# Two transformer layers: attention mixers, each followed by routed experts

A Trainium2 kernel in Tile, and a series of changes to it. Each change is traced through the code, then its result is given.

`body` runs `build` twice: a dry pass records slot events, and a second pass emits the instructions, with `fits` replaying those events to decide how far weight chunks may be prefetched. `nc.sync` loads each chunk of up to 2048 columns in the order of `plan` into one of 26 single-buffer slots, and Tile places the waits between writers and readers. After each mixer, `MoE.run` walks over units of 128 slot rows: `gather` picks tokens by one-hot matmuls, `gate_up` and `down` multiply by expert weights into PSUM banks, and `scatter` adds the weighted rows into `acc`. The first layer packs four experts of 32 rows into a unit (8 units), and the second packs two experts of 64 rows (16 units). Tokens beyond an expert's capacity are handled by a runtime `tc.If` in `overflow`.

## The kernel

This version passes the check below. Parts that the changes do not touch are left out, as marked.

~~~python
import collections
import itertools
import math
from contextlib import ExitStack
import numpy as np
import concourse.bass as bass
import concourse.tile as tile
from concourse import mybir
from concourse._compat import with_exitstack
F32 = mybir.dt.float32
F32R = mybir.dt.float32r
BF = mybir.dt.bfloat16
I32 = mybir.dt.int32
U32 = mybir.dt.uint32
AF = mybir.ActivationFunctionType
OP = mybir.AluOpType
AX = mybir.AxisListType
PSUM = bass.MemoryType.PSUM
D = 1024
T = 256
NM = 16
TA = T + NM
EPS = 1e-6
NEG = -1e30
NSLOT = 26
SPARE = (5, 3, 3, 3, 3, 3, 3, 5), (0,), (2, 2, 2, 2, 2, 2, 2, 0), (0,)
CH = 2048
ZA = 416
CAP = {1: 32, 2: 64}
PAIRS = 4
# ... lines 31 to 53 left out
CONST_GROUPS = [["ident", "iota", "pslot", "eoff", "gid"], ["tri", "freq", "mpos", "before"],
                ["dist", "dec0", "dec1", "dec2", "dec3"], ["heads"]]
SMALL = [("qn", 2), ("kvn", 1), ("aon", 4), ("con", 4), ("cw", 12), ("pmn", 8), ("sub", 1),
         ("gn1", 8), ("an2", 8), ("gn2", 8), ("pf", 8), ("fin", 8), ("br1", 40), ("br2", 40)]
def _offsets(items):
    off, r = 0, {}
    for n, w in items:
        r[n] = (off, w)
        off += w
    return r, off
def layout(i):
    f = {k: np.asarray(v) for k, v in i.items()}
    g = lambda n: f[n][0]
    o = {}
    o["x"] = f["x"][0]
    o["meta"] = f["meta_tokens"]
    kt = lambda w: w.reshape(-1, 128, w.shape[1]).transpose(1, 0, 2)
    o["xt"] = kt(o["x"].T).reshape(128, 2, 1024).transpose(1, 0, 2)
    o["mt"] = kt(o["meta"].T).reshape(128, 128)
    w = g("w_in")
    o["wa"] = kt(w[:, :ZA]).reshape(128, 2, 4 * ZA).transpose(1, 0, 2)
    cv = kt(w[:, ZA:]).reshape(128, 8, 3, 4, 128)
    cv = cv.transpose(2, 3, 0, 1, 4)[[1, 2, 0]].reshape(3, 2, 2, 128, 1024)
    o["wc"] = cv.transpose(0, 1, 3, 2, 4).reshape(6, 128, CH)
    ukv = g("w_ukv").reshape(128, 8, 2, 64).transpose(0, 2, 1, 3).reshape(128, 1024)
    o["wuq"] = kt(g("w_uq")).reshape(128, -1)
    o["wukv"] = ukv
    o["wo"] = kt(g("w_out")).reshape(128, 4, CH).transpose(1, 0, 2)
    o["sgu"] = np.concatenate([kt(g("w_sh_gate")), kt(g("w_sh_up"))], 2).reshape(128, 2, CH).transpose(1, 0, 2)
    o["sd"] = kt(g("w_sh_down")).reshape(128, 2048)
    def experts(n, wg, wu, wd):
        x, fw = 128 // CAP[n], wg.shape[2]
        fc = CH // (x * 512)
        gu = np.concatenate([wg, wu], 2).reshape(32 // x, x, 8, 128, 2 * fw).transpose(0, 2, 3, 1, 4)
        dn = wd.reshape(32 // x, x, fw // (128 * fc), fc, 128, 2, 512).transpose(0, 5, 2, 4, 3, 1, 6)
        o[f"gu{n}"], o[f"dn{n}"] = gu.reshape(-1, 8, 128, CH), dn.reshape(-1, 4, 128, CH)
    experts(1, g("w_gate"), g("w_up"), g("w_down"))
    experts(2, g("expert_w_gate_2"), g("expert_w_up_2"), g("expert_w_down_2"))
    last = g("expert_w_down_2")[30:].reshape(2, 4, 128, 4, 256).transpose(3, 2, 1, 0, 4)
    o["dn2"] = np.concatenate([o["dn2"][:-1], last.reshape(1, 4, 128, CH)], 0)
    w = kt(g("w_in_2"))
    nat = lambda a: w[:, :, a:a + 512].reshape(128, 2, CH).transpose(1, 0, 2)
    tr = lambda a: w[:, :, a:a + 512].reshape(128, 8, 2, 2, 128).transpose(2, 0, 3, 1, 4).reshape(2, 128, CH)
    o["wi2"] = np.stack([nat(1024), tr(0), tr(512), nat(2560), tr(1536), nat(2048)])
    o["wo2"] = kt(g("w_out_2")).reshape(128, 4, CH).transpose(1, 0, 2)
    o["wr"] = np.stack([np.concatenate([kt(g(a)), np.zeros((128, 8, 4), np.float32), kt(g(b))], 2).reshape(128, 320)
                        for a, b in (("w_group_router", "w_expert_router"),
                                     ("router_group_w_2", "router_expert_w_2"))])
    o["pmg"] = g("post_mix_norm")
    col = lambda v, n: v.reshape(n, 128).T
    row = lambda v: np.broadcast_to(v.reshape(1, -1), (128, v.size))
    pad = np.full((128, 4), NEG, np.float32)
    sm = {
        "qn": col(g("q_norm"), 2), "kvn": col(g("kv_norm"), 1), "aon": col(g("attn_out_norm"), 4),
        "con": col(g("conv_out_norm"), 4), "cw": g("conv_w").reshape(3, 4, 128).transpose(2, 1, 0).reshape(128, 12),
        "pmn": col(g("pre_mix_norm"), 8), "sub": col(g("da_subln_g_2"), 1),
        "gn1": col(g("pre_ffn_norm"), 8), "gn2": col(g("ffn_norm_g_2"), 8),
        "an2": col(g("attn_norm_g_2"), 8), "pf": col(g("post_ffn_norm"), 8), "fin": col(f["final_norm_g_2"], 8),
        "br1": np.concatenate([row(g("b_group_router")), pad, row(g("b_expert_router"))], 1),
        "br2": np.concatenate([row(g("router_group_b_2")), pad, row(g("router_expert_b_2"))], 1),
    }
    o["lam"] = np.concatenate([row(g(f"da_lambda_{n}_2")) for n in ("q1", "k1", "q2", "k2")], 1)
    o["small"] = np.concatenate([sm[n] for n, _ in SMALL], 1)
    cs = _consts()
    for n, grp in enumerate(CONST_GROUPS):
# ... lines 119 to 124 left out
    def __call__(self, *args, **kwargs):
        return self
    def __getattr__(self, name):
        return self
    def __exit__(self, *args):
        return None
    __getitem__ = __gt__ = __add__ = __radd__ = __enter__ = __call__
def plan():
    def experts(n):
        units = CAP[n] // 4
        for p in range(units):
            early = n == 2 and p == units - 1
            if early:
                yield from ((f"dn{n}", p - 1, j) for j in range(4))
            yield from ((f"gu{n}", p, j) for j in range(8))
            if p and not early:
                yield from ((f"dn{n}", p - 1, j) for j in range(4))
            if n == 1 and p == 2:
                yield ("sd",)
        yield from ((f"dn{n}", units - 1, j) for j in range(4))
    yield from (("wa", 0), ("wa", 1), *[("wc", j) for j in range(4)], ("wuq",), ("wukv",), ("wc", 4), ("wc", 5))
    yield from (("wo", 2), ("wo", 3), ("wo", 0), ("wo", 1), ("pmg",), ("sgu", 0), ("sgu", 1))
    yield from experts(1)
    yield from (("wi2", i, j) for i in range(3) for j in range(2))
    yield ("c2",)
    yield from (("wi2", i, j) for i in range(3, 6) for j in range(2))
    yield from (("wo2", j) for j in range(4))
    yield from experts(2)
def steps(work, n=100, other=()):
    work, other = iter(work), iter(other)
    for _ in itertools.islice(work, n):
        next(other, None)
class Builder:
    def __init__(self, ctx, tc, a, out, trace=None):
        self.ctx, self.tc, self.nc, self.a, self.out = ctx, tc, tc.nc, a, out
        self.P = ctx.enter_context(tc.tile_pool(name="keep", bufs=1))
        self.S = ctx.enter_context(tc.tile_pool(name="slots", bufs=1))
        self.empty = collections.deque(range(NSLOT))
        self.held, self.ready, self.parts = {}, {}, collections.deque()
        self.loads = list(plan())
        self.order = {k: i for i, k in enumerate(self.loads)}
        self.loaded = 0
        self.trace, self.events, self.quiet, self.spare = trace, [], False, 0
        self.T = ctx.enter_context(tc.tile_pool(name="temps", bufs=2))
        self.ps = ctx.enter_context(tc.tile_pool(name="banks", bufs=8, space=PSUM))
        cs = {k: v.shape[1] for k, v in _consts().items()}
        self.coff = [_offsets([(k, cs[k]) for k in grp]) for grp in CONST_GROUPS]
        self.soff, self.sn = _offsets(SMALL)
    def phase(self, i, j=0):
        self.spare = SPARE[i][j]
    def note(self, *event):
        if not self.quiet:
            self.events.append((self.spare, *event))
    def take(self, shape, name, dt):
        if not self.trace:
            return Nothing()
        i = self.empty.popleft()
        t = self.S.tile(shape, dt, name=name, tag=f"s{i}")
        self.held[id(t)] = (i, t)
        return t
    def slot(self, shape, name, dt=F32):
        self.note("take")
        return self.take(shape, name, dt)
    def free(self, *tiles):
        for t in tiles:
            self.note("free")
            if self.trace:
                self.empty.append(self.held.pop(id(t))[0])
        self.ahead()
    def fits(self):
        e, n = len(self.empty) - 1, self.loaded + 1
        for spare, kind, *key in self.trace[len(self.events):]:
            if kind == "load":
                need = max(0, self.order[tuple(key)] + 1 - n)
                e, n = e - need, n + need
            else:
                e += 1 if kind == "free" else -1
            if e < spare:
                return False
        return True
    def ahead(self):
        if self.trace and not self.quiet:
            while self.empty and self.loaded < len(self.loads) and self.fits():
                self.load()
    def load(self):
        key = self.loads[self.loaded]
        self.loaded += 1
        t = self.ready[key] = self.take([128, CH], "chunk", F32)
        o = 0
        for ap in self.source(key):
            self.nc.sync.dma_start(t[:, o:o + ap.shape[-1]], ap)
            o += ap.shape[-1]
    def source(self, key):
        if key[0] == "pmg":
            r = self.a["pmg"]
            return [bass.AP(tensor=r.tensor, offset=r.offset, ap=[[0, 128], [1, D]]), self.a["wr"][0]]
        if key[0] == "wa":
            return [self.a["wa"][key[1]][:, e * 832:e * 832 + 832] for e in range(2)]
        if key == ("dn2", 15, 3):
            return [self.a["dn2"][15, 3][:, e * 1024:e * 1024 + 1024] for e in range(2)]
        ap = self.a[key[0]]
        for i in key[1:]:
            ap = ap[i]
        return [ap]
    def chunk(self, *key):
        self.note("load", *key)
        if not self.trace:
            return Nothing()
        while key not in self.ready:
            self.load()
        return self.ready.pop(key)
    def bank(self):
        return self.ps.tile([128, 512], F32, name="bank")
    def tmp(self, shape, name, dt=F32, bufs=1):
        return self.T.tile(shape, dt, name=name, bufs=bufs)
    def split(self, *keys):
        self.splits = collections.deque((key, e) for key in keys for e in range(2))
    def prepare(self, n=1, eng=None):
        for _ in range(min(n, len(self.splits))):
            key, e = self.splits.popleft()
            if e == 0:
                self.raw = self.chunk(*key)
            raw, w = self.raw[:, e * 1024:e * 1024 + 1024], self.slot([128, 2, CH // 2], "w", F32R)
            self.nc.scalar.activation(w[:, 0], raw, AF.Copy)
            (eng or (self.nc.vector, self.nc.gpsimd)[e]).tensor_tensor(w[:, 1], raw, w[:, 0].bitcast(F32),
                                                                      op=OP.subtract)
            if e:
                self.free(self.raw)
            self.parts.append(w)
    def part(self, ahead=1, eng=None):
        if not self.parts:
            self.prepare()
        w = self.parts.popleft()
        self.prepare(ahead, eng)
        return w
    def halve(self, p, gain, f, hi, lo):
        b = lambda x: x.rearrange("p (k t) -> p k t", t=128)
        self.nc.vector.tensor_tensor(f, b(p), gain[:, :, None].to_broadcast([128, 4, 128]), op=OP.mult)
        self.nc.scalar.activation(hi, f, AF.Copy)
        self.nc.vector.tensor_tensor(lo, f, hi.bitcast(F32), op=OP.subtract)
    def mm3(self, out, x, w, start, stop):
        PE = self.nc.tensor
        PE.matmul(out, x[0], w[0], start=start, stop=False)
        PE.matmul(out, x[0], w[1], start=False, stop=False)
        PE.matmul(out, x[1], w[0], start=False, stop=stop)
    def const(self, t, n, eng):
        offs, w = self.coff[n]
        if eng:
            eng.dma_start(t[:, :w], self.a[f"c{n}"])
        return {k: t[:, o:o + w] for k, (o, w) in offs.items()}
    def rsqrt(self, v, n):
        r = self.tmp([128, 8], "rs", bufs=4)[:, :n]
        self.nc.gpsimd.tensor_tensor(r, v, self.mhalf[:, :n], op=OP.pow)
        return r
    def rms(self, ss, n, width):
        v = self.tmp([128, 8], "ms", bufs=3)
        self.nc.vector.tensor_scalar(v[:, :n], ss, 1.0 / width, EPS, op0=OP.mult, op1=OP.add)
        return self.rsqrt(v[:, :n], n)
    def evac(self, n, out, in_):
        if n % 2:
            self.nc.vector.tensor_copy(out, in_)
        else:
            self.nc.scalar.activation(out, in_, AF.Copy)
    def setup(self):
        nc, P, a = self.nc, self.P, self.a
        self.onesb = P.tile([128, 128], BF, name="onesb")
        nc.gpsimd.memset(self.onesb, 1.0)
        self.h = P.tile([128, 2, D], F32, name="h")
        w = self.coff[0][1]
        c0 = P.tile([128, w + self.sn + 2], F32, name="const0")
        nc.scalar.dma_start(c0, a["c0"])
        self.meta = self.slot([NM, D], "meta")
        self.k = self.const(c0, 0, None)
        self.small, self.pos = c0[:, w:w + self.sn], c0[:, w + self.sn:].bitcast(I32)
        self.s = {k: self.small[:, o:o + w] for k, (o, w) in self.soff.items()}
        self.bef = P.tile([128, 128], BF, name="bef")
        self.ones = P.tile([128, 2], F32, name="ones")
        self.ehalf = P.tile([128, 32], BF, name="ehalf")
        self.GS = P.tile([128, 768], F32R, name="GS")
        self.mhalf = P.tile([128, 8], F32, name="mhalf")
        nc.gpsimd.memset(self.mhalf, -0.5)
        nc.scalar.activation(self.ones[:, 1:2], self.mhalf[:, 0:1], AF.Copy)
        self.warm(60)
    def warm(self, n):
        p = self.bank()
        for _ in range(n):
            self.nc.tensor.matmul(p[:, 0:128], self.onesb, self.onesb, start=True, stop=True)
    def late_setup(self, before):
        nc = self.nc
        nc.gpsimd.tensor_copy(self.bef, before)
        nc.gpsimd.tensor_scalar(self.ehalf, self.k["eoff"], 1.0 / 128, None, op0=OP.mult)
        nc.gpsimd.memset(self.ones, 1.0)
    def squares(self, ss, x, t, halves=(0, 1)):
        for e in halves:
            self.nc.scalar.activation(self.bank(), x[:, t, e * 512:e * 512 + 512], AF.Square,
                                      accum_out=ss[:, t, e:e + 1])
    def root(self, r, ss, t=slice(0, 2)):
        V = self.nc.vector
        V.tensor_scalar(ss[:, t, 2], ss[:, t, 0], 1.0 / D, EPS, op0=OP.mult, op1=OP.add)
        V.scalar_tensor_tensor(ss[:, t, 3], ss[:, t, 1], 1.0 / D, ss[:, t, 2], op0=OP.mult, op1=OP.add)
        self.nc.gpsimd.tensor_tensor(r[:, t], ss[:, t, 3], self.mhalf[:, t], op=OP.pow)
    def norms(self):
        return self.tmp([128, 2, 4], "nss", bufs=3), self.tmp([128, 2], "nr", bufs=3)
    def spread(self, p, r, n=128):
        self.nc.tensor.transpose(p, r.to_broadcast([n, 128]), self.k["ident"][:n, :n])
    def row(self, out, v):
        for e in range(2):
            p = self.bank()
            for k in range(4):
                self.spread(p[:, k * 128:k * 128 + 128], v[:, 4 * e + k:4 * e + k + 1])
            self.nc.scalar.activation(out[:, e * 512:e * 512 + 512], p, AF.Copy)
    def mixer1(self):
        nc, s = self.nc, self.s
        V, A, PE = nc.vector, nc.scalar, nc.tensor
# ... lines 339 to 341 left out
        off = [self.coff[1][1]]
        def sub(shape):
            n = int(np.prod(shape[1:]))
            v = gen[:shape[0], off[0]:off[0] + n]
# ... lines 346 to 491 left out
        rope(half(kr), half(kp), cos[:, :, None, :].to_broadcast([128, 3, 2, 16]),
             sin[:, :, None, :].to_broadcast([128, 3, 2, 16]), 3)
        def conv(i, done, then=(), between=()):
            for m in range(4):
                if m in then:
# ... lines 497 to 598 left out
        PP = [self.slot([128, 2048], "P"), self.slot([128, 2048], "P")]
        P4 = lambda t, e: PP[e][:, 576 * t:576 + 1088 * t].rearrange("p (j k) -> p j k", j=4)
        P = lambda t, j: P4(t, j // 4)[:, j % 4]
        def w_out(p, x, t, e, i, w):
            self.mm3(p[t, e], [x[:, s, i, t * 128:t * 128 + 128] for s in range(2)],
                     [w[:, s, e * 512:e * 512 + 512] for s in range(2)], i == 0, i == 3)
# ... lines 605 to 639 left out
        def feat_tot(sq, t):
            sl = slice(t * 128, t * 128 + 128)
            V.tensor_reduce(tot[:, sl], sq[:, :, sl].rearrange("p k t -> p t k"), axis=AX.X, op=OP.add)
# ... lines 643 to 663 left out
        def turn_m(t):
            p = bank()
            PE.transpose(p[:, 0:128], pm[t][0], id_)
            self.evac(1, pm[t][1], p[:, 0:128])
# ... lines 668 to 770 left out
        def after(e):
            if e < 0:
                for x in ("rows", "xs", "xn"):
                    m[x] = self.slot([128, 2, D], x)
                g, gain = m["rows"][:, 0], m["rows"][:, 1]
                self.row(gain, self.s["an2"])
                self.row(g, self.s["pf"])
                for t in range(2):
                    self.nc.gpsimd.tensor_tensor(m["xn"][:, t], self.h[:, t], gain, op=OP.mult)
                self.nc.gpsimd.tensor_tensor(gain, gain, g, op=OP.mult)
                return
            for t in range(2):
                self.squares(ss, moe.acc, t, (e,))
                if e == 0:
                    self.scaled(m, moe.acc, t, 0)
                    self.gained(m, moe.acc, t, 0)
        self.link = moe, m, ss, r
        return after
    def scaled(self, m, x, t, e):
        sl = slice(e * 512, e * 512 + 512)
        self.nc.vector.tensor_tensor(m["xs"][:, t, sl], x[:, t, sl], m["rows"][:, 1, sl], op=OP.mult)
    def gained(self, m, x, t, e):
        sl = slice(e * 512, e * 512 + 512)
        self.nc.gpsimd.tensor_tensor(x[:, t, sl], x[:, t, sl], m["rows"][:, 0, sl], op=OP.mult)
    def mixer2(self):
        nc, s = self.nc, self.s
        V, A, PE = nc.vector, nc.scalar, nc.tensor
# ... lines 798 to 804 left out
        def normed_h(t, e):
            sl = slice(e * 512, e * 512 + 512)
            V.scalar_tensor_tensor(xn[:, t, sl], xs[:, t, sl], r[:, t:t + 1], xn[:, t, sl], op0=OP.mult, op1=OP.add)
# ... lines 808 to 841 left out
        def zero(z):
            nc.gpsimd.memset(z[64:128, :, 0], 0.0)
            nc.gpsimd.memset(z[0:64, :, 1], 0.0)
# ... lines 845 to 848 left out
        def nat(out, f, between=None):
# ... lines 850 to 861 left out
            for t in range(2):
                A.activation(out[:, t], p[t], f, scale=r2[:, t:t + 1])
        def tra(done, eng=None):
            for m in range(4):
                w = self.part(1, eng if m > 1 else None)
# ... lines 867 to 881 left out
        def put_q(m, p):
            for e in range(2):
                hf = slice(64 * e, 64 * e + 64)
                V.scalar_tensor_tensor(qz[hf, m, e], p[hf], 0.125, rb[hf], op0=OP.mult, op1=OP.mult)
# ... lines 886 to 1004 left out
        def w_out(t, k, w, halves=(0, 1)):
            for e in halves:
                self.mm3(pw[t, e], [m[:, k, t * 128:t * 128 + 128] for m in mT],
                         [w[:, s, e * 512:e * 512 + 512] for s in range(2)], k == 0, k == 7)
# ... lines 1009 to 1021 left out
        def added(t, e):
            he = h[:, t, e * 512:e * 512 + 512]
            V.tensor_tensor(he, he, pw[t, e], op=OP.add)
            moe.squares(t, (e,))
        def ended(t, e):
            for k in range(4, 8):
                w_out(t, k, w[k], (e,))
            added(t, e)
# ... lines 1030 to 1063 left out
        def after(q):
            if q < 0:
                made["rows"], made["out"] = self.slot([128, D], "rows"), self.slot([128, 2, D], "out")
                self.row(made["rows"], self.s["fin"])
                return
            sl = slice(q * 256, q * 256 + 256)
            for t in range(2):
                self.nc.scalar.activation(self.bank()[:, 0:256], moe.acc[:, t, sl], AF.Square,
                                          accum_out=ss[:, t, q:q + 1])
                if q < 3:
                    self.nc.gpsimd.tensor_tensor(made["out"][:, t, sl], moe.acc[:, t, sl], made["rows"][:, sl],
                                                 op=OP.mult)
# ... lines 1076 to 1093 left out
class MoE:
    def __init__(self, b, n, wr=None):
# ... lines 1096 to 1110 left out
        self.pl = b.bank()
        self.pr = b.bank()
        self.ss, self.r = b.norms()
        self.lg = self.part(2, 40)
        self.mk, self.el, self.ov = (self.Wc[:, i * 64:i * 64 + 64].rearrange("p (t e) -> p t e", t=2)
                                     for i in range(3))
        self.M = self.part(2, 2, 32)
        self.rank = self.part(2, 32)
        self.g8 = self.part(2, 8)
        self.top = self.part(2, 8)
        self.gi = self.part(2, 8).bitcast(U32)
        self.idx = self.part(2, 8).bitcast(U32)
        self.Mb = self.part(2, 16).bitcast(BF)
        self.slot = self.part(2, 2)
        self.sgs = self.part(self.U, 2, 2)
        self.rs = self.part(2)
        self.G = [b.GS[:, 0:256 * i].rearrange("p (t s) -> p t s", t=2) for i in (1, 2)]
        self.pb = []
    def part(self, *shape):
        n = int(np.prod(shape))
        v = self.misc[:, self.off:self.off + n]
        self.off += n
        if len(shape) == 1:
            return v
        names = "abc"[:len(shape)]
        return v.rearrange(f"p ({' '.join(names)}) -> p {' '.join(names)}", **dict(zip(names[1:], shape[1:])))
    def squares(self, t, halves=(0, 1)):
        self.b.squares(self.ss, self.b.h, t, halves)
    def root(self, t):
        self.b.root(self.r, self.ss, slice(t, t + 1))
    def turn(self, t, halves=(0, 1)):
        b = self.b
        g = b.s[f"gn{self.n}"]
        for j in halves:
# ... lines 1145 to 1148 left out
            b.nc.vector.tensor_tensor(self.xT[:, 4 * j:4 * j + 4, t * 128:t * 128 + 128],
                                      p.rearrange("p (k t) -> p k t", t=128),
                                      g[:, 4 * j:4 * j + 4, None].to_broadcast([128, 4, 128]), op=OP.mult)
    def logits(self, t, done=True):
        b = self.b
        p = self.pl[:, t * 40:t * 40 + 40]
# ... lines 1155 to 1158 left out
    def logged(self, t):
        b, p = self.b, self.pl[:, t * 40:t * 40 + 40]
        b.nc.vector.scalar_tensor_tensor(self.lg[:, t], p, self.r[:, t:t + 1], b.s[f"br{self.n}"],
                                         op0=OP.mult, op1=OP.add)
# ... lines 1163 to 1175 left out
    def ranked(self, t):
        b, PE = self.b, self.b.nc.tensor
        R = self.pr[:, t * 32:t * 32 + 32]
# ... lines 1179 to 1215 left out
    def onehot(self, t, s, two=False):
        V, io = self.b.nc.vector, self.b.k["iota"]
        w = 128 + 128 * two
        io, E = io[:, 0:w], self.E[:, t * w:t * w + w]
        yield V.tensor_scalar(E, io, s[:, 0:1], None, op0=OP.is_equal)
        yield V.scalar_tensor_tensor(self.G[two][:, t], io, s[:, 1:2], E, op0=OP.is_equal, op1=OP.add)
# ... lines 1222 to 1236 left out
    def shared_out(self):
        b = self.b
        sd = b.chunk("sd")
        hT = self.hids[:, 2:4, 256:512]
        for t in range(2):
            p = b.bank()
            for f in range(2):
                b.nc.tensor.transpose(p[:, f * 128:f * 128 + 128], self.hids[:, t, 256 + f * 128:384 + f * 128],
                                      b.k["ident"])
            b.nc.scalar.activation(hT[:, t], p[:, 0:256], AF.Copy)
        for t in range(2):
            for e in range(2):
                p = b.bank()
                for f in range(2):
                    b.nc.tensor.matmul(p, hT[:, t, f * 128:f * 128 + 128],
                                       sd[:, f * D + e * 512:f * D + e * 512 + 512], start=f == 0, stop=f == 1)
                o = self.acc[:, t, e * 512:e * 512 + 512]
                b.nc.vector.tensor_tensor(o, o, p, op=OP.add)
        b.free(sd)
    def weights(self):
        b = self.b
        V, A, PE = b.nc.vector, b.nc.scalar, b.nc.tensor
        for t in range(2):
            PE.matmul(self.pr[:, 64:96], b.onesb, self.Mb[:, t], start=t == 0, stop=t == 1)
        V.tensor_tensor(self.sgs, self.slot[:, None].to_broadcast([128, self.U, 2, 2]),
                        self.eoff[:, ::self.X, None, None].to_broadcast([128, self.U, 2, 2]), op=OP.subtract)
        cnt = self.part(1)
        V.tensor_reduce(cnt, self.pr[:, 64:96], axis=AX.X, op=OP.max)
        self.cnt = self.part(1).bitcast(I32)
        V.tensor_copy(self.cnt, cnt)
        ngm, gs, gw, dv, ev = (self.part(2) for _ in range(5))
        eq = self.mk[:, 0, 0:8].rearrange("p (t g) -> p t g", t=2)
        wt = self.part(2, 2)
        V.tensor_scalar(ngm, self.g8[:, :, 0], -1.0, None, op0=OP.mult)
        V.tensor_tensor(dv, self.top[:, :, 1], self.top[:, :, 0], op=OP.subtract)
        A.activation(ev, dv, AF.Exp)
        for t in range(2):
            A.activation(eq[:, t], self.lg[:, t, 0:4], AF.Exp, bias=ngm[:, t:t + 1], accum_out=gs[:, t:t + 1])
        V.tensor_tensor(gw, gs, ev, op=OP.mult)
# ... lines 1276 to 1279 left out
    def run(self, after):
        b, n = self.b, self.n
        nc, tc, a = b.nc, b.tc, b.a
        V, A, PE = nc.vector, nc.scalar, nc.tensor
        id_, kc, bank, tmp = b.k["ident"], b.k, b.bank, b.tmp
        FW, FC, C, X, U = self.FW, self.FC, self.C, self.X, self.U
        fpc = CH // (X * 512)
        self.hids, self.acc = b.slot([128, 4, 512], "hids"), None
        hids, rs = self.hids, self.rs
        x2 = b.slot([128, 2, 8, 128], "xe")
        Rc, Wc, E, M, rank, slot = self.Rc, self.Wc, self.E, self.M, self.rank, self.slot
        def slots(again):
            prod = E[:, 0:128].rearrange("p (t a e) -> p t a e", a=2, e=32)
            b0, b1 = (E[:, i * 64 + 128:i * 64 + 192].rearrange("p (t e) -> p t e", e=32) for i in range(2))
            V.tensor_scalar(b0, rank, float(C), 1e6, op0=OP.is_ge, op1=OP.mult)
            V.tensor_tensor(b0, b0, rank, op=OP.add)
            if again:
                V.tensor_scalar(b1, rank, 0.0, 1e6, op0=OP.is_lt, op1=OP.mult)
                V.tensor_tensor(b0, b0, b1, op=OP.add)
            V.tensor_tensor(b0, b0, self.eoff[:, None, :].to_broadcast([128, 2, 32]), op=OP.add)
            V.tensor_tensor(prod, M, b0[:, :, None, :].to_broadcast([128, 2, 2, 32]), op=OP.mult)
            V.tensor_reduce(slot, prod, axis=AX.X, op=OP.add)
            V.tensor_tensor(self.sgs, slot[:, None].to_broadcast([128, U, 2, 2]),
                            self.eoff[:, ::X, None, None].to_broadcast([128, U, 2, 2]), op=OP.subtract)
        def slot_rows(src, dst):
            p = bank()
            for t in range(2):
                for e in range(2):
                    b.spread(p[:, e * T + t * 128:e * T + t * 128 + 128], src[:, t, e:e + 1])
            A.activation(dst, p, AF.Copy)
        def onehot(u, two):
            for t in range(2):
                steps(self.onehot(t, self.sgs[:, u, t], two))
        def gather(u, x2, two):
# ... lines 1314 to 1319 left out
            if two:
                for j in range(4):
                    p, gain = self.pb.pop(0), b.s[f"gn{n}"]
                    if j % 2:
                        for k in (2 * j, 2 * j + 1):
                            A.activation(x2[:, :, k], p[:, k % 2 * 256:k % 2 * 256 + 256].rearrange(
                                "p (u s) -> p u s", u=2), AF.Copy, scale=gain[:, k:k + 1])
                    else:
                        V.tensor_tensor(x2[:, :, 2 * j:2 * j + 2].rearrange("p u k s -> p k u s"),
                                        p.rearrange("p (k u s) -> p k u s", k=2, u=2),
                                        gain[:, 2 * j:2 * j + 2, None, None].to_broadcast([128, 2, 2, 128]),
                                        op=OP.mult)
                return xe
            for j in range(2):
                p = self.pb.pop(0)
                gain = b.s[f"gn{n}"][:, 4 * j:4 * j + 4]
                if j:
                    for k in range(4):
                        A.activation(xe[:, 4 + k], p[:, k * 128:k * 128 + 128], AF.Copy, scale=gain[:, k:k + 1])
                else:
                    V.tensor_tensor(xe[:, 0:4], p.rearrange("p (k s) -> p k s", s=128),
                                    gain[:, :, None].to_broadcast([128, 4, 128]), op=OP.mult)
            p = bank()
            for t in range(2):
                PE.matmul(p[:, 0:1], self.G[0][:, t].bitcast(F32), self.r[:, t:t + 1], start=t == 0, stop=t == 1)
            V.tensor_copy(rs[:, u % 2:u % 2 + 1], p[:, 0:1])
            return xe
        def gate_up(xe, pair, load, done, two):
            g = [bank() for _ in range(FW // 256)]
            pp = pair % 2
            for k in range(8):
                ck = load(f"gu{n}", pair, k)
                c = ck.rearrange("p (e f) -> p e f", f=2 * FW)
                for i in range(FW // 256):
                    for e in range(X):
                        PE.matmul(g[i][e * C:e * C + C], xe[:, k, e * C:e * C + C],
                                  c[:, e, i * 512:i * 512 + 512], start=k == 0, stop=k == 7)
                done(ck)
            if two:
                hid = hids[:, 0]
                A.activation(hid, g[0], AF.Silu)
                V.tensor_tensor(hid, g[1], hid, op=OP.mult)
                return hid
            hid = hids[:, pp if n == 1 else 0, :FW]
            up = g[0][:, 256:512] if FW == 256 else g[1]
            A.activation(hid, g[0][:, :FW], AF.Silu, scale=rs[:, pp:pp + 1])
            V.scalar_tensor_tensor(hid, up, rs[:, pp:pp + 1], hid, op0=OP.mult, op1=OP.mult)
            return hid
        def hid_t(hid, pair):
            hT = hids[:, 2 + pair % 2 if n == 1 else 2, :FW]
            p = bank()
            for f in range(FC):
                PE.transpose(p[:, f * 128:f * 128 + 128], hid[:, f * 128:f * 128 + 128], id_)
            A.activation(hT, p[:, :FW], AF.Copy)
            return hT
        def quarters(hT, load, done, S, ys, wc, last):
            def put(q, half):
                t = 256 * (q % 2)
                o = ys[:, half, q // 2, t:t + 256]
                if half:
                    V.scalar_tensor_tensor(o, y[q], wc, ys[:, 0, q // 2, t:t + 256].bitcast(F32),
                                           op0=OP.mult, op1=OP.subtract)
                else:
                    A.activation(o, y[q], AF.Copy, scale=wc)
            y = []
            for q in range(4):
                ck = load("dn2", U - 1, q)
                c = ck.rearrange("p (f e d) -> p f e d", e=X, d=256)
                y.append(bank()[:, 0:256])
                for f in range(4):
                    if last and f == 2 and q == 3:
                        last(2, S, ys)
                    for e in range(X):
                        o = f * 128 + e * C
                        PE.matmul(y[q][e * C:e * C + C], hT[:, o:o + C], c[:, f, e], start=f == 0, stop=f == 3)
                done(ck)
                put(q, 0)
                put(q, 1)
                if last and 0 < q < 3:
                    last(q - 1, S, ys)
            if last:
                last(3, S, ys)
        def down(pair, hT, load, done, last=None):
            S = b.GS[:, 256:512] if n == 1 else b.GS[:, 512:768]
            wc = tmp([128, 1], "wc", bufs=2)
            pc = kc["pslot"][:, pair:pair + 1]
            V.scalar_tensor_tensor(E, Rc, pc, Wc, op0=OP.is_equal, op1=OP.mult, accum_out=wc)
            V.tensor_scalar(E[:, 0:T], Rc[:, 0:T], pc, None, op0=OP.is_equal)
            V.scalar_tensor_tensor(S, Rc[:, T:2 * T], pc, E[:, 0:T], op0=OP.is_equal, op1=OP.add)
            ys = b.slot([128, 2, 2, 512], "ys", F32R)
            if n == 2 and pair == U - 1:
                quarters(hT, load, done, S, ys, wc, last)
                return S, ys
            for i in range(2):
                y = bank()
                for q in range(2):
                    ck = load(f"dn{n}", pair, 2 * i + q)
                    if last and i and q:
                        last(S, ys)
                    c = ck.rearrange("p (f e d) -> p f e d", e=X, d=512)
                    for f in range(fpc):
                        for e in range(X):
                            o = (fpc * q + f) * 128 + e * C
                            PE.matmul(y[e * C:e * C + C], hT[:, o:o + C], c[:, f, e],
                                      start=q + f == 0, stop=fpc * q + f == FC - 1)
                    done(ck)
                A.activation(ys[:, 0, i], y, AF.Copy, scale=wc)
                V.scalar_tensor_tensor(ys[:, 1, i], y, wc, ys[:, 0, i].bitcast(F32), op0=OP.mult, op1=OP.subtract)
            return S, ys
        def scatter(S, ys, halves=(0, 1)):
            new = self.acc is None
            if new:
                self.acc = b.slot([128, 2, D], "acc")
            for e in halves:
                ps = [bank(), bank()]
                for i in range(2):
                    for t in range(2):
                        PE.matmul(ps[t], S[:, t * 128:t * 128 + 128], ys[:, i, e], start=i == 0, stop=i == 1)
                for t, p in enumerate(ps):
                    sl = slice(e * 512, e * 512 + 512)
                    o = self.acc[:, t, sl]
                    if new and n == 1:
                        V.tensor_copy(o, p)
                    else:
                        V.tensor_tensor(o, b.h[:, t, sl] if new else o, p, op=OP.add)
                if e:
                    b.free(ys)
        def experts(load, done, x2, main=False):
            two = lambda u: n == 2 and (not main or u >= PAIRS)
            xe = gather(0, x2, two(0))
            if main:
                self.weights()
            hT = None
            for p in range(U):
                if main and n == 2 and p == PAIRS - 1:
                    self.halves()
                if p < U - 1 and not (two(p + 1) and (p + 1) % 2):
                    onehot(p + 1, two(p + 1))
                early = n == 2 and p == U - 1
                if early:
                    scatter(*down(p - 1, hT, load, done))
                    if main:
                        after(-1)
                hid = gate_up(xe, p, load, done, two(p))
                if p == U - 1 and main and not early:
                    after(-1)
                if p == 0 and main:
                    slot_rows(slot, Rc)
                    slot_rows(self.wt, Wc)
                if main and n == 1 and p == 0:
                    self.shared_in(0, range(4, 8))
                    self.shared_in(1, range(8))
                if p and not early:
                    st = down(p - 1, hT, load, done)
                if p < U - 1:
                    xe = gather(p + 1, x2, two(p + 1))
                hT = hid_t(hid, p)
                if p and not early:
                    scatter(*st)
                if main and n == 1 and p == 2:
                    self.shared_out()
                if main and p == U - 5:
                    overflow()
            return hT
        def overflow():
            own = [b.slot([128, CH], "own") for _ in range(6)]
            b.quiet = True
            empty, b.empty = b.empty, collections.deque(b.held.pop(id(t))[0] for t in own if b.trace)
            ov = [b.slot([128, CH], "over") for _ in range(2)]
            keep = b.slot([128, 4, 512], "keep")
            xo = b.slot([128, 2, 8, 128], "xo")
            loads = [0]
            def load_over(name, *at):
                t = ov[loads[0] % 2]
                loads[0] += 1
                nc.gpsimd.dma_start(t, a[name][at])
                return t
            over = nc.values_load(self.cnt[0:1, 0:1], min_val=0, max_val=T)
            held = 3 if n == 1 else 2
            with tc.If(over > C, preferred_fallthrough_block=False):
                V.tensor_copy(keep[:, 3, :FW], hids[:, held, :FW])
                V.tensor_copy(keep[:, 2, 0:2], rs)
                with tc.For_i(0, T // C - 1, 1):
                    V.tensor_scalar(rank, rank, float(-C), None, op0=OP.add)
                    slots(True)
                    slot_rows(slot, Rc)
                    onehot(0, n == 2)
                    hT = experts(load_over, lambda ck: None, xo)
                    scatter(*down(U - 1, hT, load_over, lambda ck: None))
                V.tensor_scalar(rank, rank, float(T - C), None, op0=OP.add)
                slots(False)
                slot_rows(slot, Rc)
                V.tensor_copy(hids[:, held, :FW], keep[:, 3, :FW])
                V.tensor_copy(rs, keep[:, 2, 0:2])
            b.free(*ov, keep, xo)
            b.empty, own = empty, b.empty
            b.quiet = False
            for i in range(6):
                b.note("free")
            b.empty.extend(own)
            b.ahead()
        hT = experts(b.chunk, b.free, x2, True)
        def half(S, ys):
            scatter(S, ys, (0,))
            after(0)
        def quarter(q, S, ys):
            p, sl = bank(), slice(q * 256, q * 256 + 256)
            for t in range(2):
                for i in range(2):
                    PE.matmul(p[:, t * 256:t * 256 + 256], S[:, t * 128:t * 128 + 128],
                              ys[:, i, q // 2, q % 2 * 256:q % 2 * 256 + 256], start=i == 0, stop=i == 1)
            for t in range(2):
                V.tensor_tensor(self.acc[:, t, sl], self.acc[:, t, sl], p[:, t * 256:t * 256 + 256], op=OP.add)
            after(q)
        S, ys = down(U - 1, hT, b.chunk, b.free, half if n == 1 else quarter)
        if n == 1:
            scatter(S, ys, (1,))
            after(1)
        else:
            b.free(ys)
        b.free(x2, self.misc, hids, *(self.hh if n == 2 else ()))
def build(b):
    b.setup()
    moe = b.mixer1()
    b.phase(1)
    moe.run(b.between(moe))
    moe = b.mixer2()
    b.phase(3)
    moe.run(b.ending(moe))
    b.final()
@with_exitstack
def body(ctx, nc, tc, a, out):
    dry = Builder(Nothing(), Nothing(), Nothing(), Nothing())
    build(dry)
    b = Builder(ctx, tc, a, out, dry.events)
    ctx.enter_context(tc.manual_schedule())
    build(b)
def kernel(**inputs):
# ... lines 1558 to 1561 left out
    for name, v in layout(inputs).items():
        arrays[f"in_{name}_dram"] = v
        a[name] = nc.dram_tensor(f"in_{name}_dram", v.shape, mybir.dt.from_np(v.dtype), kind="ExternalInput").ap()
    out = nc.dram_tensor("out_0_dram", (T, D), F32, kind="ExternalOutput").ap()
# ... lines 1566 to 1570 left out
~~~

## The check

Each version is built for the chip and then run in the instruction-level simulator with its race detector on. The run must end, and the outputs must be finite and agree with the reference within bounds. A version can fail by a data race (a PSUM bank conflict among them), a semaphore race, a deadlock, NaN or inf, wrong values, a read of memory that it has not written, or a refusal by the build. The simulator fills memory that was never written with NaN and refuses most reads of bytes that still belong to an earlier tile. Tile gives a tile its slot at its first write; tiles of one tag take their slots in the order in which the code first writes them, while other ready work may be reordered; a deadlock over slots is found when the kernel is built.

## Change 1, to the kernel above

This one passes the check and is taken as given; some later changes start from it.

~~~diff
--- before.py
+++ after.py
@@ -84,8 +84,12 @@
     def experts(n, wg, wu, wd):
         x, fw = 128 // CAP[n], wg.shape[2]
         fc = CH // (x * 512)
-        gu = np.concatenate([wg, wu], 2).reshape(32 // x, x, 8, 128, 2 * fw).transpose(0, 2, 3, 1, 4)
-        dn = wd.reshape(32 // x, x, fw // (128 * fc), fc, 128, 2, 512).transpose(0, 5, 2, 4, 3, 1, 6)
+        if n == 2:
+            gu = np.concatenate([wg, wu], 2).reshape(16, 2, 4, 2, 128, 1024).transpose(0, 2, 1, 4, 3, 5)
+            dn = wd.reshape(16, 2, 4, 128, 2, 512).transpose(0, 4, 1, 3, 2, 5)
+        else:
+            gu = np.concatenate([wg, wu], 2).reshape(32 // x, x, 8, 128, 2 * fw).transpose(0, 2, 3, 1, 4)
+            dn = wd.reshape(32 // x, x, fw // (128 * fc), fc, 128, 2, 512).transpose(0, 5, 2, 4, 3, 1, 6)
         o[f"gu{n}"], o[f"dn{n}"] = gu.reshape(-1, 8, 128, CH), dn.reshape(-1, 4, 128, CH)
     experts(1, g("w_gate"), g("w_up"), g("w_down"))
     experts(2, g("expert_w_gate_2"), g("expert_w_up_2"), g("expert_w_down_2"))
@@ -163,7 +167,8 @@
         self.held, self.ready, self.parts = {}, {}, collections.deque()
         self.loads = list(plan())
         self.order = {k: i for i, k in enumerate(self.loads)}
-        self.loaded = 0
+        self.same, self.ended = {}, []
+        self.loaded, self.counts, self.loads_of = 0, None, {}
         self.trace, self.events, self.quiet, self.spare = trace, [], False, 0
         self.T = ctx.enter_context(tc.tile_pool(name="temps", bufs=2))
         self.ps = ctx.enter_context(tc.tile_pool(name="banks", bufs=8, space=PSUM))
@@ -179,6 +184,7 @@
         if not self.trace:
             return Nothing()
         i = self.empty.popleft()
+        self.same.pop(i, None)
         t = self.S.tile(shape, dt, name=name, tag=f"s{i}")
         self.held[id(t)] = (i, t)
         return t
@@ -189,7 +195,11 @@
         for t in tiles:
             self.note("free")
             if self.trace:
-                self.empty.append(self.held.pop(id(t))[0])
+                i = self.held.pop(id(t))[0]
+                self.empty.append(i)
+                if any(t is x for x in self.ended):
+                    self.same[i] = t
+                    self.ended = [x for x in self.ended if x is not t]
         self.ahead()
     def fits(self):
         e, n = len(self.empty) - 1, self.loaded + 1
@@ -1125,7 +1135,7 @@
         self.sgs = self.part(self.U, 2, 2)
         self.rs = self.part(2)
         self.G = [b.GS[:, 0:256 * i].rearrange("p (t s) -> p t s", t=2) for i in (1, 2)]
-        self.pb = []
+        self.pb, self.ys = [], None
     def part(self, *shape):
         n = int(np.prod(shape))
         v = self.misc[:, self.off:self.off + n]
@@ -1260,6 +1270,11 @@
             PE.matmul(self.pr[:, 64:96], b.onesb, self.Mb[:, t], start=t == 0, stop=t == 1)
         V.tensor_tensor(self.sgs, self.slot[:, None].to_broadcast([128, self.U, 2, 2]),
                         self.eoff[:, ::self.X, None, None].to_broadcast([128, self.U, 2, 2]), op=OP.subtract)
+        if self.n == 2:
+            counts = self.part(32).bitcast(I32)
+            V.tensor_copy(counts, self.pr[:, 64:96])
+            if b.trace:
+                b.counts = counts
         cnt = self.part(1)
         V.tensor_reduce(cnt, self.pr[:, 64:96], axis=AX.X, op=OP.max)
         self.cnt = self.part(1).bitcast(I32)
@@ -1347,7 +1362,16 @@
         def gate_up(xe, pair, load, done, two):
             g = [bank() for _ in range(FW // 256)]
             pp = pair % 2
-            for k in range(8):
+            for k in range(0, 8 if n == 2 else 0, 2):
+                cs = [load(f"gu{n}", pair, k + e) for e in range(2)]
+                for kk in range(2):
+                    for i in range(2):
+                        for e in range(2):
+                            PE.matmul(g[i][e * C:e * C + C], xe[:, k + kk, e * C:e * C + C],
+                                      cs[e][:, kk * 1024 + i * 512:kk * 1024 + i * 512 + 512],
+                                      start=k + kk == 0, stop=k + kk == 7)
+                done(*cs)
+            for k in range(8 if n == 1 else 0):
                 ck = load(f"gu{n}", pair, k)
                 c = ck.rearrange("p (e f) -> p e f", f=2 * FW)
                 for i in range(FW // 256):
@@ -1406,13 +1430,22 @@
             V.scalar_tensor_tensor(E, Rc, pc, Wc, op0=OP.is_equal, op1=OP.mult, accum_out=wc)
             V.tensor_scalar(E[:, 0:T], Rc[:, 0:T], pc, None, op0=OP.is_equal)
             V.scalar_tensor_tensor(S, Rc[:, T:2 * T], pc, E[:, 0:T], op0=OP.is_equal, op1=OP.add)
-            ys = b.slot([128, 2, 2, 512], "ys", F32R)
+            if n == 1 or self.ys is None:
+                self.ys = b.slot([128, 2, 2, 512], "ys", F32R)
+            ys = self.ys
             if n == 2 and pair == U - 1:
                 quarters(hT, load, done, S, ys, wc, last)
                 return S, ys
             for i in range(2):
                 y = bank()
-                for q in range(2):
+                if n == 2:
+                    cs = [load(f"dn{n}", pair, 2 * i + e) for e in range(2)]
+                    for f in range(4):
+                        for e in range(2):
+                            PE.matmul(y[e * C:e * C + C], hT[:, f * 128 + e * C:f * 128 + e * C + C],
+                                      cs[e][:, f * 512:f * 512 + 512], start=f == 0, stop=f == 3)
+                    done(*cs)
+                for q in range(2 if n == 1 else 0):
                     ck = load(f"dn{n}", pair, 2 * i + q)
                     if last and i and q:
                         last(S, ys)
@@ -1442,7 +1475,7 @@
                         V.tensor_copy(o, p)
                     else:
                         V.tensor_tensor(o, b.h[:, t, sl] if new else o, p, op=OP.add)
-                if e:
+                if e and n == 1:
                     b.free(ys)
         def experts(load, done, x2, main=False):
             two = lambda u: n == 2 and (not main or u >= PAIRS)
@@ -1504,8 +1537,8 @@
                     slots(True)
                     slot_rows(slot, Rc)
                     onehot(0, n == 2)
-                    hT = experts(load_over, lambda ck: None, xo)
-                    scatter(*down(U - 1, hT, load_over, lambda ck: None))
+                    hT = experts(load_over, lambda *ck: None, xo)
+                    scatter(*down(U - 1, hT, load_over, lambda *ck: None))
                 V.tensor_scalar(rank, rank, float(T - C), None, op0=OP.add)
                 slots(False)
                 slot_rows(slot, Rc)
@@ -1537,6 +1570,7 @@
             after(1)
         else:
             b.free(ys)
+            self.ys = None
         b.free(x2, self.misc, hids, *(self.hh if n == 2 else ()))
 def build(b):
     b.setup()
~~~

## Change 2, on top of change 1

This one passes the check and is taken as given; some later changes start from it.

~~~diff
--- before.py
+++ after.py
@@ -184,7 +184,6 @@
         if not self.trace:
             return Nothing()
         i = self.empty.popleft()
-        self.same.pop(i, None)
         t = self.S.tile(shape, dt, name=name, tag=f"s{i}")
         self.held[id(t)] = (i, t)
         return t
@@ -195,11 +194,7 @@
         for t in tiles:
             self.note("free")
             if self.trace:
-                i = self.held.pop(id(t))[0]
-                self.empty.append(i)
-                if any(t is x for x in self.ended):
-                    self.same[i] = t
-                    self.ended = [x for x in self.ended if x is not t]
+                self.empty.append(self.held.pop(id(t))[0])
         self.ahead()
     def fits(self):
         e, n = len(self.empty) - 1, self.loaded + 1
@@ -219,11 +214,25 @@
     def load(self):
         key = self.loads[self.loaded]
         self.loaded += 1
-        t = self.ready[key] = self.take([128, CH], "chunk", F32)
+        kept = key[0] in ("gu2", "dn2") and self.trace and self.same.get(self.empty[0])
+        if kept:
+            t = self.ready[key] = kept
+            self.held[id(t)] = (self.empty.popleft(), t)
+        else:
+            t = self.ready[key] = self.take([128, CH], "chunk", F32)
         o = 0
+        some = self.some(key) if kept else {}
         for ap in self.source(key):
-            self.nc.sync.dma_start(t[:, o:o + ap.shape[-1]], ap)
+            self.nc.sync.dma_start(t[:, o:o + ap.shape[-1]], ap, **some)
             o += ap.shape[-1]
+    def some(self, key):
+        if not self.counts or key[0] not in ("gu2", "dn2") or key[:2] == ("dn2", 15):
+            return {}
+        e = 2 * key[1] + key[2] % 2
+        if e not in self.loads_of:
+            self.loads_of[e] = self.nc.values_load(self.counts[0:1, e:e + 1], engines=[mybir.EngineType.SP],
+                                                   min_val=0, max_val=T)
+        return {"cond": self.loads_of[e] > 0}
     def source(self, key):
         if key[0] == "pmg":
             r = self.a["pmg"]
@@ -242,7 +251,10 @@
             return Nothing()
         while key not in self.ready:
             self.load()
-        return self.ready.pop(key)
+        t = self.ready.pop(key)
+        if key[0] in ("gu2", "dn2"):
+            self.ended.append(t)
+        return t
     def bank(self):
         return self.ps.tile([128, 512], F32, name="bank")
     def tmp(self, shape, name, dt=F32, bufs=1):
~~~

## Change 3, on top of change 2

~~~diff
--- before.py
+++ after.py
@@ -167,7 +167,6 @@
         self.held, self.ready, self.parts = {}, {}, collections.deque()
         self.loads = list(plan())
         self.order = {k: i for i, k in enumerate(self.loads)}
-        self.same, self.ended = {}, []
         self.loaded, self.counts, self.loads_of = 0, None, {}
         self.trace, self.events, self.quiet, self.spare = trace, [], False, 0
         self.T = ctx.enter_context(tc.tile_pool(name="temps", bufs=2))
@@ -214,14 +213,9 @@
     def load(self):
         key = self.loads[self.loaded]
         self.loaded += 1
-        kept = key[0] in ("gu2", "dn2") and self.trace and self.same.get(self.empty[0])
-        if kept:
-            t = self.ready[key] = kept
-            self.held[id(t)] = (self.empty.popleft(), t)
-        else:
-            t = self.ready[key] = self.take([128, CH], "chunk", F32)
+        t = self.ready[key] = self.take([128, CH], "chunk", F32)
         o = 0
-        some = self.some(key) if kept else {}
+        some = self.some(key)
         for ap in self.source(key):
             self.nc.sync.dma_start(t[:, o:o + ap.shape[-1]], ap, **some)
             o += ap.shape[-1]
@@ -251,10 +245,7 @@
             return Nothing()
         while key not in self.ready:
             self.load()
-        t = self.ready.pop(key)
-        if key[0] in ("gu2", "dn2"):
-            self.ended.append(t)
-        return t
+        return self.ready.pop(key)
     def bank(self):
         return self.ps.tile([128, 512], F32, name="bank")
     def tmp(self, shape, name, dt=F32, bufs=1):
@@ -1147,7 +1138,7 @@
         self.sgs = self.part(self.U, 2, 2)
         self.rs = self.part(2)
         self.G = [b.GS[:, 0:256 * i].rearrange("p (t s) -> p t s", t=2) for i in (1, 2)]
-        self.pb, self.ys = [], None
+        self.pb = []
     def part(self, *shape):
         n = int(np.prod(shape))
         v = self.misc[:, self.off:self.off + n]
@@ -1442,9 +1433,7 @@
             V.scalar_tensor_tensor(E, Rc, pc, Wc, op0=OP.is_equal, op1=OP.mult, accum_out=wc)
             V.tensor_scalar(E[:, 0:T], Rc[:, 0:T], pc, None, op0=OP.is_equal)
             V.scalar_tensor_tensor(S, Rc[:, T:2 * T], pc, E[:, 0:T], op0=OP.is_equal, op1=OP.add)
-            if n == 1 or self.ys is None:
-                self.ys = b.slot([128, 2, 2, 512], "ys", F32R)
-            ys = self.ys
+            ys = b.slot([128, 2, 2, 512], "ys", F32R)
             if n == 2 and pair == U - 1:
                 quarters(hT, load, done, S, ys, wc, last)
                 return S, ys
@@ -1487,7 +1476,7 @@
                         V.tensor_copy(o, p)
                     else:
                         V.tensor_tensor(o, b.h[:, t, sl] if new else o, p, op=OP.add)
-                if e and n == 1:
+                if e:
                     b.free(ys)
         def experts(load, done, x2, main=False):
             two = lambda u: n == 2 and (not main or u >= PAIRS)
@@ -1582,7 +1571,6 @@
             after(1)
         else:
             b.free(ys)
-            self.ys = None
         b.free(x2, self.misc, hids, *(self.hh if n == 2 else ()))
 def build(b):
     b.setup()
~~~

The change drops the `kept` path, so `load` takes a new tile for every chunk and passes the result of `some` to its DMA, and `down` takes a `ys` per pair again. Two things are to be checked: whether every chunk byte that the matmuls read is written when `cond` is false, and whether each `ys` is freed exactly once after its last read.

`weights` sets `b.counts` in the second layer, so later `gu2` and `dn2` loads get `{"cond": self.loads_of[e] > 0}`, with `dn2` of pair 15 exempt. `source` returns one access of 2048 columns, so one skipped DMA leaves all 8192 bytes per partition of the tile unwritten. `load` has just obtained that tile from `take`, which creates a new tile on tag `s{i}`; nothing else writes it. `min_val=0` admits an expert without tokens, yet `gate_up` and `down` issue the matmuls on `cs[e]` for every expert.

For such an expert, PE reads a new chunk whose slot bytes still belong to the tile that used the slot before, and the simulator refuses that read. On a chip the earlier tile's bytes, if finite, would do no harm, because `wc` and `S` are 0 on rows without a token.

`ys` is taken per `down`. `scatter` frees it at `e` equal to 1, and the final second-layer unit frees it by `b.free(ys)` without calling `scatter`. That is one free each, after the last reading matmul. The version breaks at the unwritten chunk.

Verdict: it reads memory that it has not written, or goes out of bounds.

Result: the version read memory that it had not written, or went out of bounds.

~~~text
RuntimeError: Attempt to read data for sbuf tensor chunk_8650 (id: 532) accessed memory that's potentially conflicting with
  - chunk_6388 (line 186, id: 474)
~~~

## Change 4, on top of change 1

~~~diff
--- before.py
+++ after.py
@@ -221,9 +221,18 @@
         self.loaded += 1
         t = self.ready[key] = self.take([128, CH], "chunk", F32)
         o = 0
+        some = self.some(key)
         for ap in self.source(key):
-            self.nc.sync.dma_start(t[:, o:o + ap.shape[-1]], ap)
+            self.nc.sync.dma_start(t[:, o:o + ap.shape[-1]], ap, **some)
             o += ap.shape[-1]
+    def some(self, key):
+        if not self.counts or key[0] not in ("gu2", "dn2") or key[:2] == ("dn2", 15):
+            return {}
+        e = 2 * key[1] + key[2] % 2
+        if e not in self.loads_of:
+            self.loads_of[e] = self.nc.values_load(self.counts[0:1, e:e + 1], engines=[mybir.EngineType.SP],
+                                                   min_val=0, max_val=T)
+        return {"cond": self.loads_of[e] > 0}
     def source(self, key):
         if key[0] == "pmg":
             r = self.a["pmg"]
@@ -242,7 +251,10 @@
             return Nothing()
         while key not in self.ready:
             self.load()
-        return self.ready.pop(key)
+        t = self.ready.pop(key)
+        if key[0] in ("gu2", "dn2"):
+            self.ended.append(t)
+        return t
     def bank(self):
         return self.ps.tile([128, 512], F32, name="bank")
     def tmp(self, shape, name, dt=F32, bufs=1):
~~~

The change makes `load` pass a `cond` from `some`, taken from `counts`, to the DMAs of `gu2` and `dn2` chunks, and makes `chunk` append those tiles to `ended`. Two things are to be checked: whether `counts` index `e` names the expert whose weights the chunk holds, and whether a tile from `take` has all its read bytes written when `cond` is false.

Chunk `("gu2", p, 2 * step + e)` holds expert `2 * p + e`, and so does `("dn2", p, 2 * i + e)`; in both, `key[2] % 2` is e. `self.pr[:, 64:96]` sums the 32 columns of `Mb` over both token tiles through `onesb`, so column `2 * key[1] + key[2] % 2` counts that expert's tokens. Pair 15 of `dn2`, packed by quarters, is exempt. The index names the right expert.

`load` calls `take` for every key, and `take` builds a new tile on tag `s{i}`. Its single writer is the DMA over 2048 columns. With a count of 0, which `min_val=0` admits, `cond` is false and none of the 8192 bytes per partition is written. `ended` and `same` are filled by `chunk` and `free`, but `load` never consults them.

`gate_up` and `down` still issue their matmuls on `cs[e]`. They read a new chunk whose bytes still belong to the previous tile of that slot, and the simulator refuses the read. On a chip the stale bytes, if finite, would meet rows where `S` and `wc` are 0.

Verdict: it reads memory that it has not written, or goes out of bounds.

Result: the version read memory that it had not written, or went out of bounds.

~~~text
RuntimeError: Attempt to read data for sbuf tensor chunk_8632 (id: 506) accessed memory that's potentially conflicting with
  - chunk_6381 (line 188, id: 466)
~~~

## Change 5, to the kernel above

This one passes the check and is taken as given; a later change starts from it.

~~~diff
--- before.py
+++ after.py
@@ -1504,8 +1504,8 @@
                     slots(True)
                     slot_rows(slot, Rc)
                     onehot(0, n == 2)
-                    hT = experts(load_over, lambda ck: None, xo)
-                    scatter(*down(U - 1, hT, load_over, lambda ck: None))
+                    hT = experts(load_over, lambda *ck: None, xo)
+                    scatter(*down(U - 1, hT, load_over, lambda *ck: None))
                 V.tensor_scalar(rank, rank, float(T - C), None, op0=OP.add)
                 slots(False)
                 slot_rows(slot, Rc)
@@ -1537,6 +1537,7 @@
             after(1)
         else:
             b.free(ys)
+            self.ys = None
         b.free(x2, self.misc, hids, *(self.hh if n == 2 else ()))
 def build(b):
     b.setup()
~~~

## Change 6, on top of change 5

~~~diff
--- before.py
+++ after.py
@@ -84,8 +84,12 @@
     def experts(n, wg, wu, wd):
         x, fw = 128 // CAP[n], wg.shape[2]
         fc = CH // (x * 512)
-        gu = np.concatenate([wg, wu], 2).reshape(32 // x, x, 8, 128, 2 * fw).transpose(0, 2, 3, 1, 4)
-        dn = wd.reshape(32 // x, x, fw // (128 * fc), fc, 128, 2, 512).transpose(0, 5, 2, 4, 3, 1, 6)
+        if n == 2:
+            gu = np.concatenate([wg, wu], 2).reshape(16, 2, 4, 2, 128, 1024).transpose(0, 2, 1, 4, 3, 5)
+            dn = wd.reshape(16, 2, 4, 128, 2, 512).transpose(0, 4, 1, 3, 2, 5)
+        else:
+            gu = np.concatenate([wg, wu], 2).reshape(32 // x, x, 8, 128, 2 * fw).transpose(0, 2, 3, 1, 4)
+            dn = wd.reshape(32 // x, x, fw // (128 * fc), fc, 128, 2, 512).transpose(0, 5, 2, 4, 3, 1, 6)
         o[f"gu{n}"], o[f"dn{n}"] = gu.reshape(-1, 8, 128, CH), dn.reshape(-1, 4, 128, CH)
     experts(1, g("w_gate"), g("w_up"), g("w_down"))
     experts(2, g("expert_w_gate_2"), g("expert_w_up_2"), g("expert_w_down_2"))
@@ -163,7 +167,7 @@
         self.held, self.ready, self.parts = {}, {}, collections.deque()
         self.loads = list(plan())
         self.order = {k: i for i, k in enumerate(self.loads)}
-        self.loaded = 0
+        self.loaded, self.counts, self.loads_of = 0, None, {}
         self.trace, self.events, self.quiet, self.spare = trace, [], False, 0
         self.T = ctx.enter_context(tc.tile_pool(name="temps", bufs=2))
         self.ps = ctx.enter_context(tc.tile_pool(name="banks", bufs=8, space=PSUM))
@@ -1347,7 +1351,16 @@
         def gate_up(xe, pair, load, done, two):
             g = [bank() for _ in range(FW // 256)]
             pp = pair % 2
-            for k in range(8):
+            for k in range(0, 8 if n == 2 else 0, 2):
+                cs = [load(f"gu{n}", pair, k + e) for e in range(2)]
+                for kk in range(2):
+                    for i in range(2):
+                        for e in range(2):
+                            PE.matmul(g[i][e * C:e * C + C], xe[:, k + kk, e * C:e * C + C],
+                                      cs[e][:, kk * 1024 + i * 512:kk * 1024 + i * 512 + 512],
+                                      start=k + kk == 0, stop=k + kk == 7)
+                done(*cs)
+            for k in range(8 if n == 1 else 0):
                 ck = load(f"gu{n}", pair, k)
                 c = ck.rearrange("p (e f) -> p e f", f=2 * FW)
                 for i in range(FW // 256):
@@ -1537,7 +1550,6 @@
             after(1)
         else:
             b.free(ys)
-            self.ys = None
         b.free(x2, self.misc, hids, *(self.hh if n == 2 else ()))
 def build(b):
     b.setup()
~~~

The change repacks `gu2` and `dn2` in `layout`, makes `gate_up` load second-layer chunks in pairs, adds the fields `counts` and `loads_of`, and removes the assignment to `self.ys`. Two things are to be checked: whether the slices of `cs` in `gate_up` match the new `gu2`, and whether the `rearrange` of `ck` in `down` matches the new `dn2`.

`gu2` is now (pair, step, e, partition, kk, f). `gate_up` loads chunk `k + e` for even k and reads column `kk * 1024 + i * 512` against `xe[:, k + kk, e * C:e * C + C]`, so expert, contraction block and gate or up half all agree. `done(*cs)` passes two tiles, which both `b.free` and `lambda *ck: None` accept. The first place holds.

`dn2` is now (pair, i, e, partition, f, d): chunk `2 * i + q` holds all four 128-row blocks of expert q alone. `down` still splits it by `"p (f e d) -> p f e d"` with `e=X`, so `c[:, f, e]` is block `2 * f + e` of expert q. It is multiplied with `hT` at `(fpc * q + f) * 128 + e * C`, which is block `2 * q + f` of expert e.

Only q = f = e = 0 and q = f = e = 1 agree; the other six of eight products pair hidden values with foreign weights. For q = 0, f = 0, e = 1, expert 1's block 0 meets expert 0's block 1. This happens in pairs 0 to 14, and `scatter` adds those wrong rows into `acc`, so the output values are wrong.

Verdict: it gives wrong values.

Result: the version gave wrong values.

~~~text
output 0 (1, 256, 1024): relative error 9.886e-01 (under 2e-2 is asked for); farthest at (0, 58, 632): 12.598140716552734 for -27.856691360473633
~~~

## Change 7, on top of change 2

~~~diff
--- before.py
+++ after.py
@@ -184,6 +184,7 @@
         if not self.trace:
             return Nothing()
         i = self.empty.popleft()
+        self.same.pop(i, None)
         t = self.S.tile(shape, dt, name=name, tag=f"s{i}")
         self.held[id(t)] = (i, t)
         return t
@@ -194,7 +195,11 @@
         for t in tiles:
             self.note("free")
             if self.trace:
-                self.empty.append(self.held.pop(id(t))[0])
+                i = self.held.pop(id(t))[0]
+                self.empty.append(i)
+                if any(t is x for x in self.ended):
+                    self.same[i] = t
+                    self.ended = [x for x in self.ended if x is not t]
         self.ahead()
     def fits(self):
         e, n = len(self.empty) - 1, self.loaded + 1
~~~

The change restores the recording of ended expert chunks into `same` in `free`, and its removal in `take`, so that `load` can reuse a `kept` tile under `cond`. Two things are to be checked: whether the tile in `same` is still the last one written in its slot, and whether a skipped load leaves finite bytes that contribute zero to the output.

`free` stores a tile in `same[i]` only if `chunk` put it in `ended`, hence only a `gu2` or `dn2` chunk. Any `take` of slot i, including those of `overflow`, runs `self.same.pop(i, None)` before making another tile on tag `s{i}`. An entry found for `empty[0]` is therefore the last tile made in that slot. The `kept` branch pops the same index from `empty` into `held`, so the accounting of slots is unchanged.

A tile's first load comes through `take` with `some` equal to `{}`, so all 2048 columns receive finite weights. A later load under a false `cond` leaves that same tile's earlier weights, which are written bytes of its own. `cs[e]` feeds only rows `e * C` to `e * C + C`, so the other expert is untouched.

A count of 0 means no entry of `Rc` equals `pc` on those rows. `wc` and the row of `S` are then 0, both halves of `ys` are 0, as a finite `y` is multiplied by 0, and `scatter` adds 0. Pair 15 of `dn2`, read by `quarters`, always loads.

Verdict: it passes the check.

Result: the version passed the check.

## Change 8, on top of change 2

~~~diff
--- before.py
+++ after.py
@@ -84,12 +84,8 @@
     def experts(n, wg, wu, wd):
         x, fw = 128 // CAP[n], wg.shape[2]
         fc = CH // (x * 512)
-        if n == 2:
-            gu = np.concatenate([wg, wu], 2).reshape(16, 2, 4, 2, 128, 1024).transpose(0, 2, 1, 4, 3, 5)
-            dn = wd.reshape(16, 2, 4, 128, 2, 512).transpose(0, 4, 1, 3, 2, 5)
-        else:
-            gu = np.concatenate([wg, wu], 2).reshape(32 // x, x, 8, 128, 2 * fw).transpose(0, 2, 3, 1, 4)
-            dn = wd.reshape(32 // x, x, fw // (128 * fc), fc, 128, 2, 512).transpose(0, 5, 2, 4, 3, 1, 6)
+        gu = np.concatenate([wg, wu], 2).reshape(32 // x, x, 8, 128, 2 * fw).transpose(0, 2, 3, 1, 4)
+        dn = wd.reshape(32 // x, x, fw // (128 * fc), fc, 128, 2, 512).transpose(0, 5, 2, 4, 3, 1, 6)
         o[f"gu{n}"], o[f"dn{n}"] = gu.reshape(-1, 8, 128, CH), dn.reshape(-1, 4, 128, CH)
     experts(1, g("w_gate"), g("w_up"), g("w_down"))
     experts(2, g("expert_w_gate_2"), g("expert_w_up_2"), g("expert_w_down_2"))
@@ -184,6 +180,7 @@
         if not self.trace:
             return Nothing()
         i = self.empty.popleft()
+        self.same.pop(i, None)
         t = self.S.tile(shape, dt, name=name, tag=f"s{i}")
         self.held[id(t)] = (i, t)
         return t
@@ -194,7 +191,11 @@
         for t in tiles:
             self.note("free")
             if self.trace:
-                self.empty.append(self.held.pop(id(t))[0])
+                i = self.held.pop(id(t))[0]
+                self.empty.append(i)
+                if any(t is x for x in self.ended):
+                    self.same[i] = t
+                    self.ended = [x for x in self.ended if x is not t]
         self.ahead()
     def fits(self):
         e, n = len(self.empty) - 1, self.loaded + 1
~~~

The change returns `gu2` and `dn2` in `layout` to the packing used before, and restores the upkeep of `same` in `take` and `free`. Two things are to be checked: whether the tile that `same` gives for `empty[0]` is the last one written in that slot, and whether the slices of `cs` in `gate_up` and `down` match the packing in `layout`.

`take` runs `self.same.pop(i, None)` before making a tile on slot i, and `free` records only chunks listed in `ended`. An entry for `empty[0]` is therefore the last tile made in that slot, and its first load was unconditional. The first place holds.

`gu2` is again (pair, k, partition, e, f): chunk k holds contraction block k of both experts. `gate_up` reads chunk `k + e` at `kk * 1024 + i * 512`, which is block `k + e` of expert kk, and multiplies it with block `k + kk` of expert e. They agree only where `e` equals `kk`, half of the products. In `dn2`, `cs[e]` at `f * 512` is block `2 * e + f // 2` of expert `f % 2`, while block f of expert e is wanted; two of eight agree.

A second fault is that `some` tests one expert's count for a chunk that holds both, so a skip drops the neighbour's weights too. That needs a count of 0. The wrong pairing is met first, from pair 0 on, and spoils the values in `acc`.

Verdict: it gives wrong values.

Result: the version gave wrong values.

~~~text
output 0 (1, 256, 1024): relative error 1.116e+00 (under 2e-2 is asked for); farthest at (0, 249, 385): 27.34492301940918 for -18.909893035888672
~~~

## Change 9, on top of change 2

~~~diff
--- before.py
+++ after.py
@@ -184,6 +184,7 @@
         if not self.trace:
             return Nothing()
         i = self.empty.popleft()
+        self.same.pop(i, None)
         t = self.S.tile(shape, dt, name=name, tag=f"s{i}")
         self.held[id(t)] = (i, t)
         return t
@@ -194,7 +195,11 @@
         for t in tiles:
             self.note("free")
             if self.trace:
-                self.empty.append(self.held.pop(id(t))[0])
+                i = self.held.pop(id(t))[0]
+                self.empty.append(i)
+                if any(t is x for x in self.ended):
+                    self.same[i] = t
+                    self.ended = [x for x in self.ended if x is not t]
         self.ahead()
     def fits(self):
         e, n = len(self.empty) - 1, self.loaded + 1
@@ -1282,11 +1287,6 @@
             PE.matmul(self.pr[:, 64:96], b.onesb, self.Mb[:, t], start=t == 0, stop=t == 1)
         V.tensor_tensor(self.sgs, self.slot[:, None].to_broadcast([128, self.U, 2, 2]),
                         self.eoff[:, ::self.X, None, None].to_broadcast([128, self.U, 2, 2]), op=OP.subtract)
-        if self.n == 2:
-            counts = self.part(32).bitcast(I32)
-            V.tensor_copy(counts, self.pr[:, 64:96])
-            if b.trace:
-                b.counts = counts
         cnt = self.part(1)
         V.tensor_reduce(cnt, self.pr[:, 64:96], axis=AX.X, op=OP.max)
         self.cnt = self.part(1).bitcast(I32)
@@ -1374,16 +1374,7 @@
         def gate_up(xe, pair, load, done, two):
             g = [bank() for _ in range(FW // 256)]
             pp = pair % 2
-            for k in range(0, 8 if n == 2 else 0, 2):
-                cs = [load(f"gu{n}", pair, k + e) for e in range(2)]
-                for kk in range(2):
-                    for i in range(2):
-                        for e in range(2):
-                            PE.matmul(g[i][e * C:e * C + C], xe[:, k + kk, e * C:e * C + C],
-                                      cs[e][:, kk * 1024 + i * 512:kk * 1024 + i * 512 + 512],
-                                      start=k + kk == 0, stop=k + kk == 7)
-                done(*cs)
-            for k in range(8 if n == 1 else 0):
+            for k in range(8):
                 ck = load(f"gu{n}", pair, k)
                 c = ck.rearrange("p (e f) -> p e f", f=2 * FW)
                 for i in range(FW // 256):
~~~

The change restores the upkeep of `same` in `take` and `free`, removes the writing of `counts` in `weights`, and returns `gate_up` to one chunk per step for both layers. Two things are to be checked: whether the `rearrange` of `ck` in `gate_up` matches the `gu2` packing in `layout`, and whether a `kept` tile is fully reloaded before it is read.

`gu2` in `layout` is (pair, step, e, partition, kk, f): chunk `2 * step + e` holds expert e alone, with two contraction blocks side by side. `gate_up` now takes chunk k and splits it by `"p (e f) -> p e f"`, so `c[:, e, i * 512:i * 512 + 512]` is block `2 * (k // 2) + e` of expert `k % 2`. It is multiplied with `xe[:, k, e * C:e * C + C]`, which is block k of expert e.

The two agree only where `k % 2` equals e. For k = 0 and e = 1, expert 1's rows of block 0 meet expert 0's weights of block 1. Half of the products summed into `g[i]` are foreign in all sixteen pairs, and no wait or slot is violated.

`counts` is no longer written, so `self.counts` stays `None` and `some` returns `{}`. Each `kept` tile gets an unconditional DMA over all 2048 columns, and Tile orders it after the old reads and before the new ones; the reload is complete. The wrong hidden values go on through `down` and `scatter` into `acc`, and the output is wrong.

Verdict: it gives wrong values.

Result: the version gave wrong values.

~~~text
output 0 (1, 256, 1024): relative error 9.851e-01 (under 2e-2 is asked for); farthest at (0, 135, 777): -3.2623698711395264 for 40.83549880981445
~~~
